# A change to a kernel

A Trainium2 kernel in raw Bass. Each change is traced through the code before it is run; then its result is given, and at the end why.

## The inputs

From the reference program:

~~~python
D_MODEL = 1024
BATCH = 1
SEQ = 256
DEPTH = 2
D_MIX = D_MODEL
SSD_INNER = D_MIX // 2
SSD_HEAD_DIM = 64
SSD_HEADS = SSD_INNER // SSD_HEAD_DIM
SSD_GROUPS = 2
SSD_STATE = 128
SSD_CONV = 4
SSD_CHUNK = 128
SSD_XBC = SSD_INNER + 2 * SSD_GROUPS * SSD_STATE
POOL_WIDTH = D_MIX // 4
POOL_GROUPS = 4
POOL_GROUP_DIM = POOL_WIDTH // POOL_GROUPS
ATTN_WIDTH = D_MIX - SSD_INNER - POOL_WIDTH
ATTN_HEAD_DIM = 64
ATTN_HEADS = ATTN_WIDTH // ATTN_HEAD_DIM
ROPE_DIM = ATTN_HEAD_DIM // 4
ROPE_THETA = 500000.0
MOBA_BLOCK = 256
MOBA_TOPK = 3
MOBA_QCHUNK = 64
D_FF = 2816
RMS_EPS = 1e-6
OFF_Z = 0
OFF_XBC = OFF_Z + SSD_INNER
OFF_DT = OFF_XBC + SSD_XBC
OFF_POOL = OFF_DT + SSD_HEADS
OFF_Q = OFF_POOL + POOL_WIDTH
OFF_K = OFF_Q + ATTN_WIDTH
OFF_V = OFF_K + ATTN_WIDTH
IN_COLS = OFF_V + ATTN_WIDTH
GRID_W = 64
CTX_LEN = 256
HEAD_DIM = 64
N_HEADS_A = 8
N_KV_A = 2
N_HEADS_B = 8
N_KV_B = 2
G_A = N_HEADS_A // N_KV_A
G_B = N_HEADS_B // N_KV_B
QA = N_HEADS_A * HEAD_DIM
def setup_inputs(seed=0):
    out = dict(first_inputs(seed))
    for name, value in second_inputs(seed + 1).items():
        if name != "x":
            out[name + "_2"] = value
    return out
def setup_inputs(seed=0):
    import zlib
    import numpy as np
    out = dict(_drawn_inputs(seed))
    spreads = {}
    factors = {'conv_b': 4.274,
     'ctx_2': 6.201,
     'ada_b_2': 4.182,
     'norm1_g_2': 3.318,
     'norm2_g_2': 3.616,
     'qnorm_a_2': 8.0,
     'knorm_a_2': 8.0,
     'qnorm_b_2': 8.0,
     'knorm_b_2': 8.0,
     'sink_b_2': 8.0}
    for name, (base, spread) in spreads.items():
        noise = np.random.default_rng([zlib.crc32(name.encode()), seed]).standard_normal(out[name].shape)
        drawn = base * np.exp(spread * noise) if base else spread * noise
        out[name] = jnp.asarray(drawn.astype(out[name].dtype))
    for name, factor in factors.items():
        out[name] = (out[name] * factor).astype(out[name].dtype)
    return out
~~~

## The kernel

This version passes the check below. Parts that the changes do not touch are left out, as marked.

~~~python
from contextlib import ExitStack, contextmanager
import numpy as np
import concourse.bass as bass
from concourse import mybir
F32 = mybir.dt.float32
F32R = mybir.dt.float32r
ACT = mybir.ActivationFunctionType
ALU = mybir.AluOpType
AX = mybir.AxisListType.X
P = 128
S = 256
NT = S // P
D = 1024
KD = D // P
DEPTH = 2
# ... lines 16 to 18 left out
FC = 256
FB = FC // P
N1 = F1 // FC
NX = FE // FC
NM = NE * NX
GC = 512
PIECE = 2048
# ... lines 26 to 32 left out
TALL = NE - len(CAPS)
MID = TALL - 1
NWIDE = MID
SLOTS = sum(CAPS)
OFFS = tuple(sum(CAPS[:i]) for i in range(len(CAPS)))
LAST = NE - 1
# ... lines 39 to 109 left out
    def loop(self, engine, label, turns, start=0):
        before = dict(self.count)
# ... lines 112 to 119 left out
def moe_order():
    kinds = "MM" + "NM" * 11 + "M" + "NNN" + "N" + "NNNW" * 13 + "NNW" + "LLW" + "LW" * 11 + "LWW"
    of = {"W": iter([(r, j) for r in range(NWIDE) for j in range(NX)]), "M": iter([(MID, j) for j in range(NX)]),
# ... lines 123 to 140 left out
HOME = [n % 3 if n < FIRST else (n - FIRST + 3) % RAWS for n in range(len(PIECES))]
# ... lines 142 to 147 left out
def build(nc, T, out, mods, kept):
    ctx = ExitStack()
    with ctx:
# ... lines 151 to 158 left out
        sem = Sems()
# ... lines 160 to 162 left out
        x_hi, x_lo = sb("x_hi", [P, KD, S], F32R), sb("x_lo", [P, KD, S], F32R)
        ht_hi, ht_lo = sb("ht_hi", [P, FB, S], F32R), sb("ht_lo", [P, FB, S], F32R)
        res = sb("res", [P, NT, D])
        xn = sb("xn", [P, NT, D])
        gbc = sb("gbc", [P, D])
        gcol = sb("gcol", [P, 4, KD])
        sg = sb("sg", [P, NT, FC])
        hb = sb("hb", [P, NT, FC])
        st = sb("st", [P, 2, NT])
        ident = sb("ident", [P, P])
# ... lines 173 to 178 left out
        mod = sb("mod", [P, KD, S])
# ... lines 180 to 185 left out
        def over(name, at, shape, dt=F32):
            size = 4 * int(np.prod(shape[1:]))
            assert shared_at + at + size <= shared_end, (name, at, size)
            return nc.alloc_sbuf_tensor_at(name, shape, dt, offset=shared_at + at)
# ... lines 190 to 195 left out
        e_hi = over("e_hi", e_at, [P, PIECE], F32R)
        e_lo = over("e_lo", e_at + 4 * PIECE, [P, PIECE], F32R)
        route_at = 4 * (ARENA + KD * S + 2 * P + 3 * P + 2 * S)
        assert e_at + 8 * PIECE <= route_at
        route = over("route", route_at, [P, 1344])
        psum = ctx.enter_context(nc.psum_tensor("psum", [P, 8, 512], F32))
        Y = psum[:, 0:4, :].rearrange("p (t h) n -> p t (h n)", t=NT)
        TB, MB = psum[:, 6, :], psum[:, 7, :]
        def f(ap):
            return ap.bitcast(F32)
        def area(at, *shape):
            n = int(np.prod(shape))
            assert at + n <= ARENA, (at, n)
            ap = arena[:, at:at + n]
# ... lines 210 to 277 left out
        before, count_to = rpart(0, P), rpart(P, P)
# ... lines 279 to 294 left out
        BH = P // 2
# ... lines 296 to 324 left out
        def _(sp):
# ... lines 326 to 343 left out
            def ffn(label, wg, wu, wd, after, ada=None, loaded=False):
                if not loaded:
                    gate_up(wg, wu, 0)
                    gate_up(wg, wu, FC)
                if ada is None:
                    with seen.loop(sp, label, N1 - 2) as i:
                        gate_up(wg, wu, i * FC + 2 * FC)
                        down(wd, i * FC)
                else:
                    sp.wait_ge(sem["res_ready"], seen("res_ready", ada[2] * NT))
                    sp.sem_inc(sem["past_wait"], 1)
                    with seen.loop(sp, label, 4) as i:
                        for q in range(2):
                            sp.wait_ge(sem[f"ada_acc{q}"], seen(f"ada_acc{q}"))
                            sp.sem_inc(sem["past_wait"], 1)
                            sp.dma_start(adaw[:, q], kview(ada[0])[:, :, bass.ds(i * 2 * AC + (ada[1] * 8 + q) * AC, AC)]
                                         ).then_inc(sem[f"ada_in{q}"], 16)
                            gate_up(wg, wu, i * 2 * FC + (2 + q) * FC)
                            down(wd, i * 2 * FC + q * FC)
                    gate_up(wg, wu, (N1 - 1) * FC)
                    down(wd, (N1 - 3) * FC)
                for n in (N1 - 2, N1 - 1):
                    after[n - N1 + 2]()
                    down(wd, n * FC)
            def layer(l):
                W = {k: T[k][l] for k in ("ff1_w_gate", "ff1_w_up", "ff1_w_down", "w_in", "w_out",
                                          "ff2_w_gate", "ff2_w_up", "ff2_w_down")}
                ffn("sp_ff1", W["ff1_w_gate"], W["ff1_w_up"], W["ff1_w_down"],
                    [lambda: plain(W["w_in"], *IN_UNITS[0]), lambda: plain(W["w_in"], *IN_UNITS[1])],
                    ada=(T["ada_w_2"][l], 0, 1), loaded=l > 0)
# ... lines 374 to 419 left out
            for n, (what, c) in enumerate(PIECES):
# ... lines 421 to 427 left out
                to, arrived = raws[HOME[n]], sem[f"m_raw{HOME[n]}"]
# ... lines 429 to 444 left out
        def _(pool):
            seen = Seen()
            seen.count["ada_row"] = 2
            M = mods
# ... lines 449 to 484 left out
            def link(ins):
                ins.then_inc(sem["pool_step"], 1)
                pool.wait_ge(sem["pool_step"], seen("pool_step"))
            def gains_in():
                pool.wait_ge(sem["x_lo"], seen("x_lo", KD))
# ... lines 490 to 493 left out
                    pool.dma_start(gcol[:, i, 0:src.shape[1]], src, allow_slow_non_contiguous=True).then_inc(sem["gain"], 16)
            def row(src):
                pool.wait_ge(sem["res_ready"], seen("res_ready", NT))
                pool.sem_inc(sem["past_wait"], 1)
                pool.dma_start(gbc[:], bc(src)).then_inc(sem["gain_row"], 16)
            def pool_branch(l):
                W = T["pool_w"][l]
# ... lines 501 to 504 left out
                src, dst = a, b
                link(nc.gpsimd.tensor_copy(um[:], a[:, :, PAD:n]))
                for g in range(4):
# ... lines 508 to 514 left out
                    src, dst = dst, src
                nc.gpsimd.tensor_tensor(um[:], pm[:], um[:], ALU.subtract).then_inc(sem["pooled"], 1)
            def mixer_loads(l):
                for dst, src in [(convw, T["conv_w"][l].rearrange("j (c p) -> p j c", p=P)),
# ... lines 519 to 523 left out
                    pool.dma_start(dst, src, allow_slow_non_contiguous=True).then_inc(sem["mix_par"], 16)
            for l in range(DEPTH):
# ... lines 526 to 534 left out
                for c in range(2):
                    pool.dma_start(crow[c], T["ada_b_2"][0][bass.ds(l * D + c * GC, GC)].unsqueeze(0)).then_inc(sem["ctx_bias"], 16)
                pool_branch(l)
                for c in range(2):
                    pool.wait_ge(sem["ctx_row"], seen("ctx_row", 2))
                    pool.sem_inc(sem["past_wait"], 1)
                    pool.dma_start(M[0, 0, bass.ds(l * D + c * GC, GC)].unsqueeze(0), crow[c]).then_inc(sem["ctx_stored"], 16)
                gains_in()
                pool.dma_start(gcol[:, 0, 0:4], colsof(T["ssd_norm"][l]), allow_slow_non_contiguous=True).then_inc(sem["gain"], 16)
                pool.dma_start(gcol[:, 0, 4:6], colsof(T["pool_scale"][l]), allow_slow_non_contiguous=True).then_inc(sem["gain"], 16)
                nc.gpsimd.memset(gcol[:, 0, 6:8], 1.0).then_inc(sem["gain_one"], 1)
# ... lines 546 to 581 left out
        def _(pe):
# ... lines 583 to 591 left out
            def keep_busy(bank, n):
                for _ in range(n):
                    pe.matmul(bank[:, 0:P], ident[:], ident[:], start=True, stop=True)
            def split_in():
                for j in range(2):
                    pe.wait_ge(sem[f"split{j}"], seen(f"split{j}"))
            def wview(n):
# ... lines 599 to 605 stand in the diff
                    fresh[0] = 0
# ... lines 607 to 614 stand in the diff
                                  k == 0, k == KD - 1)
                    if rows and t == 0:
                        ins.then_inc(sem["y0"], 1)
# ... lines 618 to 620 left out
            def plain_tr(outs, n, last=True):
                wh, wl = wview(n)
                m = min(P, n)
                for c, o in enumerate(outs):
                    for k in range(KD):
                        x_in(k)
                        a, b = (w[:, k // 4, k % 4, c * P:c * P + m] for w in (wh, wl))
                        pe.matmul(o, a, x_hi[:, k, :], start=k == 0, stop=False, skip_group_check=True)
                        pe.matmul(o, b, x_hi[:, k, :], start=False, stop=False, skip_group_check=True)
                        ins = pe.matmul(o, a, x_lo[:, k, :], start=False, stop=k == KD - 1, skip_group_check=True)
                if last:
                    ins.then_inc(sem["a_done"], 1)
                    par[0] ^= 1
            def halves(bank):
                return [psum[:, b, h * S:(h + 1) * S] for b in bank for h in range(2)]
# ... lines 636 to 643 stand in the diff
                                  x_hi[:, k, t * P:(t + 1) * P], x_lo[:, k, t * P:(t + 1) * P],
                                  wh, wl, k == 0, k == KD - 1)
                    ins.then_inc(sem["a_done"] if t else sem["gu0"], 1)
                par[0] ^= 1
            def down(first, last):
                if last:
                    keep_busy(MB, 11)
# ... lines 651 to 677 left out
            def ffn(label, n, ada=False):
                gate_up(); turn_hidden()
                gate_up(); down(True, False)
                if ada:
                    column_sum(0)
                turn_hidden()
                with seen.loop(pe, label, (n - 3) // 2 - ada):
                    for q in range(2):
                        gate_up(); down(False, False)
                        if ada:
                            column_sum(1 - q)
                        turn_hidden()
                if ada:
                    gate_up(); down(False, False); column_sum(1); turn_hidden()
                    gate_up(); down(False, False); turn_hidden()
                for _ in range(1 + (n - 3) % 2):
                    gate_up(); down(False, False); turn_hidden()
                down(False, True)
# ... lines 696 to 722 left out
            def moe_gather():
# ... lines 724 to 726 left out
                for r in range(TALL, NE):
                    i = r - TALL
                    _, at = tall(r)
                    for t in range(NT):
                        of = twice[:, t].rearrange("p a n -> p (a n)") if r == LAST else onehot[t][:, at]
                        b, o = (6 + i // 2, (i % 2) * S) if i < 4 else (3, 0)
                        ins = pe.transpose(psum[0:summed(r), b, o + t * P:o + (t + 1) * P], of, ident[:])
                for r in range(TALL, NE):
                    rows, at = tall(r)
# ... lines 736 to 745 left out
            def moe_gate_up(c):
# ... lines 747 to 753 left out
                rows, at = (P, None) if r < TALL or r == LAST else tall(r)
                for t in range(2 if r < TALL else 1):
                    if t and c:
                        pe.wait_ge(sem["m_ht"], c)
                    for k in range(KD):
# ... lines 759 to 764 left out
                        if r == LAST or r == MID and t:
                            both = (x_both if r == LAST else b2)[:, k, :]
# ... lines 767 to 807 left out
            def moe_spread(r):
# ... lines 809 to 820 left out
                for t in range(NT):
                    to = spread[0:rows, r - TALL, t * P:(t + 1) * P]
# ... lines 823 to 827 left out
            def moe_turn(c):
                r, j = ORDER[c]
                to = psum[:, banks_of(c)[0], :]
# ... lines 831 to 861 left out
            def to_x(busy=0, after=5, step=1):
                keep_busy(TB, busy)
                for t in range(NT):
                    pe.wait_ge(sem["xn_ready"], seen("xn_ready"))
                    for k in range(KD):
                        if t and k == KD // 2:
                            pe.wait_ge(sem["xn_ready"], seen("xn_ready"))
                        ins = pe.transpose(psum[:, k // 2, (k % 2) * S + t * P:(k % 2) * S + (t + 1) * P],
                                           xn[:, t, k * P:(k + 1) * P], ident[:])
                        if t and k % 2:
# ... lines 872 to 877 stand in the diff
                split_in(); plain_tr([MB[0:8, 0:S]], 8)
                split_in(); plain_tr(halves((4, 5)), GC)
                split_in(); plain_tr(halves((0, 1)), GC)
# ... lines 881 to 886 left out
                for i in range(2):
                    for t in range(NT):
                        ins = pe.transpose(TB[:, (i * 2 + t) * 8:(i * 2 + t) * 8 + 8],
# ... lines 890 to 906 left out
                def context_sum(bank):
                    event("ctx_row")
                    pe.matmul(bank[0:1, :], four[:], ctx_part, start=True, stop=True).then_inc(sem["ctx_sum"], 1)
# ... lines 910 to 978 left out
                to_x(5, step=2)
                for c in range(2):
                    split_in()
                    plain_tok([psum[:, 2 * t + c, :] for t in range(NT)], GC, rows=c == 1)
# ... lines 983 to 992 stand in the diff
                split_in(); plain_tok([psum[:, b + t, :] for t in range(NT)], GC)
            to_x(after=0)
            event("heads_out")
# ... lines 996 to 1024 left out
            def values(u):
                n, gh, _, bank = values_of(u)
# ... lines 1027 to 1038 left out
            for p in range(PAIRS):
# ... lines 1040 to 1045 left out
                for v in range(2):
# ... lines 1047 to 1049 left out
                    for j in range(4):
                        ins = pe.transpose(psum[:, 4 + v, j * P:(j + 1) * P], prob2[p % 2][:, v, j * P:(j + 1) * P], ident[:])
                    ins.then_inc(sem["pT2_psum"], 1)
            pe.wait_ge(sem["pT2"], 2 * PAIRS)
            values(PAIRS - 2)
# ... lines 1055 to 1061 stand in the diff
                    event("conv_free")
                split_in(); plain_tr(halves((b, b + 1)), GC)
            fresh[0] = 1
            for c in range(2):
                split_in(); plain_tok([psum[:, 2 * t + c, :] for t in range(NT)], GC, rows=c == 1)
            to_x(14)
            split_in(); plain_tr([TB[0:NE, 0:S]], NE)
            pe.wait_ge(sem["m_rows"], 1)
            for t in range(NT):
                ins = pe.transpose(MB[:, t * NE:(t + 1) * NE], lg_rows[:, t * P:(t + 1) * P], ident[0:NE, 0:NE])
# ... lines 1072 to 1074 left out
        def _(act):
# ... lines 1076 to 1078 left out
            def go(*a, **k):
                return nc.scalar.activation(*a, **k)
            def link(ins):
                ins.then_inc(sem["act_step"], 1)
                act.wait_ge(sem["act_step"], seen("act_step"))
            def event(name):
                act.wait_ge(sem[name], seen(name))
# ... lines 1086 to 1102 left out
            def hidden_hi():
                event("t_psum")
                go(ht_hi[:].rearrange("p b s -> p (b s)"), TB, ACT.Copy).then_inc(sem["ht_hi"], 1)
            def period(u, ahead):
# ... lines 1107 to 1111 left out
                go(sg[:, 0, :], psum[:, 4, 0:FC], ACT.Silu).then_inc(sem["sg0"], 1)
# ... lines 1113 to 1115 left out
                go(sg[:, 1, :], psum[:, 5, 0:FC], ACT.Silu).then_inc(sem["sg1"], 1)
            def ffn(label, n, nxt, split=False):
                period(0, None if split else PIECE)
                with seen.loop(act, label, (n - 2) // 2):
                    for _ in range(2):
                        period(1, PIECE)
                if n % 2:
                    period(1, PIECE)
                period(1, nxt)
                split_a()
                act.wait_ge(sem["d_done"], seen("d_free"))
                act.wait_ge(sem["raw2"], seen("raw2", 16))
                go(d_hi[:, 0:D], raw[:, 2, 0:D], ACT.Copy).then_inc(sem["hi"], 1)
                hidden_hi()
                go(d_hi[:, D:2 * D], raw[:, 2, D:2 * D], ACT.Copy).then_inc(sem["hi"], 1)
                table(ACT.Sqrt)
            def table(func):
                c = 1 + (ACT.Sqrt, ACT.Silu, ACT.Exp).index(func)
                go(warm[:, c:c + 1], warm[:, 0:1], func)
            def root(t, width, double):
                go(st[:, 1, t:t + 1], st[:, 0, t:t + 1], ACT.Sqrt, scale=(4.0 if double else 1.0) / width,
                   bias=epsc[:, 1:2] if double else epsc[:, 0:1]).then_inc(sem["root"], 1)
            squared = mod[:].rearrange("p k s -> p (k s)")[:, 0:D]
            def norm_rows(src, wait, double=False, to=lambda t: xn[:, t, :], done="act_step"):
                for t in range(NT):
                    wait(t)
                    go(to(t), src(t), ACT.Square, accum_out=st[:, 0, t:t + 1]).then_inc(sem[done], 1)
                    act.wait_ge(sem[done], seen(done))
                    root(t, D, double)
            def pre_norm(src=lambda t: res[:, t, :], wait=lambda t: event("res_ready")):
# ... lines 1146 to 1151 stand in the diff
                else:
                    unit()
            def ffn_done(n):
                def wait(t):
                    if t == 0:
                        event("y0")
                    else:
                        act.wait_ge(sem["d_done"], seen("y_done", n))
                return wait
            def to_x(shifted=True):
                event("scale")
                for k in range(KD):
                    if k % 2 == 0:
                        event("xt_psum")
                    both = dict(bias=gcol[:, 1, k:k + 1], scale=gcol[:, 3, k:k + 1])
                    ins = go(x_hi[:, k, :], psum[:, k // 2, (k % 2) * S:(k % 2) * S + S], ACT.Identity, **both)
                    if shifted and k % 2:
                        ins = go(mod[:, k, :], psum[:, k // 2, (k % 2) * S:(k % 2) * S + S], ACT.Identity, **both)
                    ins.then_inc(sem["x_hi"], 1)
            def mixer():
# ... lines 1172 to 1201 left out
                go(zs, psum[:, 0:2, :], ACT.Silu).then_inc(sem["z_out"], 1)
# ... lines 1203 to 1208 left out
                go(xn[:, :, 512:768], MB.rearrange("p (t n) -> p t n", t=NT), ACT.Copy).then_inc(sem["pool_out"], 1)
# ... lines 1210 to 1229 left out
                for t in range(NT):
                    root(t, SSD_IN, False)
                act.wait_ge(sem["ctx_stored"], seen("ctx_stored", 32))
                to_x(False)
                split_a()
# ... lines 1235 to 1244 stand in the diff
                post_norm(ffn_done(N1), True)
# ... lines 1246 to 1258 stand in the diff
            for t in range(NT):
                for v in range(2):
                    ins = go(q5[:, t, 0, v], heads(psum[:, 4 + t, v * 256:(v + 1) * 256]), ACT.Copy)
# ... lines 1262 to 1264 left out
            go(qsq3[:, :, 0:512], qq[:, :, 0:512], ACT.Square).then_inc(sem["q_out"], 1)
# ... lines 1266 to 1280 left out
            go(qsq3[:, :, 512:1024], qq[:, :, 512:1024], ACT.Square).then_inc(sem["q_out"], 1)
            go(ksq[:, 512:1024], kk[:, 2:4, :].rearrange("p t n -> p (t n)"), ACT.Square).then_inc(sem["squares"], 1)
            event("head_ssq")
            go(rms, rms, ACT.Sqrt, scale=1.0 / 64, bias=epsc[:, 0:1]).then_inc(sem["head_root"], 1)
# ... lines 1285 to 1289 left out
            go(ksq[:, 0:512], kk[:, 0:2, :].rearrange("p t n -> p (t n)"), ACT.Square).then_inc(sem["squares"], 1)
            event("head_ssq")
            go(ctx_rms, ctx_rms, ACT.Sqrt, scale=1.0 / 64, bias=epsc[:, 0:1]).then_inc(sem["head_root"], 1)
# ... lines 1293 to 1295 left out
            go(x_hi[:, 0:4, :], blocks[:, 0:4], ACT.Copy).then_inc(sem["qk_hi2"], 1)
            go(x_hi[:, 4:8, :], blocks[:, 4:8], ACT.Copy).then_inc(sem["qk_hi2"], 1)
            event("qk2_psum")
            go(k_hi, psum[:, 4:6, :], ACT.Copy).then_inc(sem["qk_hi2"], 1)
            def exps(p):
                act.wait_ge(sem["amax2"], p + 1)
                h = heads_of(p)
                for v in range(2):
                    n = 2 * p + v
                    go(prob2[p % 2][:, v, :], psum[:, 2 * (p % 2) + v, :], ACT.Exp, scale=rms[:, h][:, v:v + 1], bias=sm2[:, 1, n:n + 1],
                       accum_out=sm2[:, 2, n:n + 1]).then_inc(sem["probs2"], 1)
# ... lines 1307 to 1317 left out
            def values_out(n, half=None):
                k, q, at = out_of(n, half)
                act.wait_ge(sem["pv2_psum"], 2 * n + (1 if half == 0 else 2))
                go(out_t[64:P, k, q], psum[64:P, 5 if half else 7, at].rearrange("p (g q) -> p g q", q=P), ACT.Copy).then_inc(sem["out_v1"], 1)
            def out_hi(k, done):
                act.wait_ge(sem["out_v1"], done)
                act.wait_ge(sem["out_v0"], done)
                go(x_hi[:, k:k + 2, :], out_t[:, k:k + 2, :], ACT.Copy).then_inc(sem["x_hi"], 2)
# ... lines 1326 to 1336 left out
            table(ACT.Sqrt)
            for half in range(2):
                values_out(3, half)
                out_hi(4 + 2 * half, 4 + half)
# ... lines 1341 to 1347 stand in the diff
                    split_a()
                unit()
                go(cg, psum[:, 4 + 2 * half:6 + 2 * half, :].rearrange("p b (h s) -> p (b h) s", s=S), ACT.Copy).then_inc(sem["cg"], 1)
# ... lines 1351 to 1355 left out
            for k in range(KD):
                go(x_hi[:, k, :], mod[:, k, :], ACT.Copy).then_inc(sem["x_hi"], 1)
# ... lines 1358 to 1366 left out
            def hi(n):
                what, c = PIECES[n]
                act.wait_ge(sem[f"m_raw{HOME[n]}"], RAW_AT[n])
                if what < 2:
                    if c > 1:
                        act.wait_ge(sem["m_half"], HALVES[c - 1])
                    to = a_hi[:, c % 2, what, :]
                else:
# ... lines 1375 to 1378 left out
                    to = down_hi[c % 2][:]
                of = raws[HOME[n]]
                if n < 2:
                    to, of = a_hi[:, 0, :, n * D:(n + 1) * D], of.rearrange("p (i n) -> p i n", n=D)
                go(to, of, ACT.Copy).then_inc(sem["m_hi"], 1)
            def gathered2(pair):
                act.wait_ge(sem["m_xg"], pair + 1)
                for k in (2 * pair, 2 * pair + 1):
                    of = psum[:, k // 2, (k % 2) * S:(k % 2) * S + P + BH]
# ... lines 1388 to 1390 left out
            def gathered(k):
                act.wait_ge(sem["m_xg"], KD // 2 + k + 1)
                bank = k % 3
                go(xg_hi[:, k, :], psum[:, bank, 0:PLAIN], ACT.Identity, bias=gcol[:, 1, k:k + 1],
                   scale=gcol[:, 3, k:k + 1])
                go(x_both[:, k, 0:P // 2], psum[:, bank, PLAIN:SLOTS], ACT.Identity, bias=gcol[:, 1, k:k + 1],
                   scale=gcol[:, 3, k:k + 1]).then_inc(sem["m_xg_hi"], 1)
# ... lines 1398 to 1416 left out
            def moe_silu(c, t):
# ... lines 1418 to 1420 left out
                if r == LAST or r == MID and t:
# ... lines 1422 to 1425 left out
                    go(sg[0:BH, 0, :], sg[0:BH, 0, :], ACT.Silu).then_inc(sem["m_sg"], 1)
                    return
                go(sg[0:rows, t, :], psum[0:rows, banks_of(c)[t], 0:FC], ACT.Silu).then_inc(sem["m_sg"], 1)
            def moe_hidden_hi(c):
                r, j = ORDER[c]
                act.wait_ge(sem["m_turned"], c + 1)
                of = psum[:, banks_of(c)[0], :]
# ... lines 1433 to 1471 left out
        def _(dve):
# ... lines 1473 to 1476 left out
            dve.sem_inc(sem["x_lo"], KD)
# ... lines 1478 to 1485 left out
            def link(ins):
                ins.then_inc(sem["dve_step"], 1)
                dve.wait_ge(sem["dve_step"], seen("dve_step"))
            def event(name, n=1):
                dve.wait_ge(sem[name], seen(name, n))
# ... lines 1491 to 1494 left out
            def split_piece(j, n=PIECE):
                event("hi")
                V.tensor_tensor(a_lo[:, par[0], j, 0:n], raw[:, j, 0:n], f(a_hi[:, par[0], j, 0:n]),
                                ALU.subtract).then_inc(sem[f"split{j}"], 1)
# ... lines 1499 to 1502 left out
            def split_d():
                event("hi")
                V.tensor_tensor(d_lo[:], raw[:, 2, :], f(d_hi[:]), ALU.subtract).then_inc(sem["split2"], 1)
            def hidden_lo():
                event("ht_hi")
                V.tensor_tensor(ht_lo[:].rearrange("p b s -> p (b s)"), TB, f(ht_hi[:]).rearrange("p b s -> p (b s)"),
                                ALU.subtract).then_inc(sem["ht"], 1)
            def hidden(t, scale):
# ... lines 1511 to 1514 left out
                else:
                    V.scalar_tensor_tensor(hb[:, t, :], sg[:, t, :], scale(t), up, ALU.mult, ALU.mult).then_inc(sem[f"h{t}"], 1)
            def period(u, ahead, scale=None, ada=None):
# ... lines 1518 to 1524 left out
                if ada is not None:
# ... lines 1526 to 1534 left out
                    ins.then_inc(sem[f"ada_acc{ada}"], 1)
                hidden(1, scale)
                if ada is not None:
                    event("ada_sum")
                    event(f"ada_bias{ada}", 16)
                    V.tensor_tensor(adar[:, ada, :], MB[:, 0:AQ], adar[:, ada, :], ALU.add).then_inc(sem["ada_row"], 1)
            def ffn(label, n, nxt, scale=None, ada=False, split=False):
                s = scale or (lambda u: None)
                period(0, None if split else PIECE, s(0))
                with seen.loop(dve, label, (n - 2) // 2) as i:
                    for q in range(2):
                        period(1, PIECE, s(i * 2 + (1 + q)), q if ada else None)
                if n % 2:
                    period(1, PIECE, s(n - 2))
                period(1, nxt, s(n - 1))
                split_a()
                event("hi")
                V.tensor_tensor(d_lo[:, 0:D], raw[:, 2, 0:D], f(d_hi[:, 0:D]), ALU.subtract).then_inc(sem["d_half"], 1)
                hidden_lo()
                event("hi")
                V.tensor_tensor(d_lo[:, D:2 * D], raw[:, 2, D:2 * D], f(d_hi[:, D:2 * D]), ALU.subtract).then_inc(sem["split2"], 1)
                unit_skip(n)
            def pre_norm(src=lambda t: res[:, t, :]):
                for t in range(NT):
                    event("root")
                    link(V.reciprocal(st[:, 1, t:t + 1], st[:, 1, t:t + 1]))
                    for c in (slice(0, D),) if t == 0 else (slice(0, D // 2), slice(D // 2, D)):
                        V.tensor_scalar(xn[:, t, c], src(t)[:, c], st[:, 1, t:t + 1], None, ALU.mult).then_inc(sem["xn_ready"], 1)
            def to_x(n_gain=1, extra=None):
                event("gain", 16 * n_gain)
                if extra:
                    event(extra)
                V.scalar_tensor_tensor(gcol[:, 3, :], gcol[:, 2, :], 1.0, gcol[:, 0, :], ALU.add, ALU.mult).then_inc(sem["scale"], 1)
                for pair in range(KD // 2):
                    event("x_hi", 2)
                    for k in (2 * pair, 2 * pair + 1):
                        of = psum[:, k // 2, (k % 2) * S:(k % 2) * S + S]
                        if n_gain < 3:
                            V.scalar_tensor_tensor(x_lo[:, k, :], of, gcol[:, 3, k:k + 1], f(x_hi[:, k, :]),
                                                   ALU.mult, ALU.subtract).then_inc(sem["x_lo"], 1)
                            continue
                        if k % 2 == 0:
                            link(V.tensor_scalar(mod[:, k, :], of, gcol[:, 3, k:k + 1], gcol[:, 1, k:k + 1], ALU.mult, ALU.add))
                        V.tensor_tensor(x_lo[:, k, :], mod[:, k, :], f(x_hi[:, k, :]), ALU.subtract).then_inc(sem["x_lo"], 1)
            def rows_done(t):
# ... lines 1580 to 1583 left out
            def ffn_done(n):
                def wait(t):
                    if t == 0:
                        event("y0")
# ... lines 1588 to 1593 stand in the diff
                    wait(t)
                    if normed:
                        event("y_squared")
                    link(V.tensor_tensor(xn[:, t, :], Y[:, t, :], gbc[:], ALU.mult))
                    if normed:
                        event("root")
                        link(V.reciprocal(st[:, 1, t:t + 1], st[:, 1, t:t + 1]))
                        ins = V.scalar_tensor_tensor(res[:, t, :], xn[:, t, :], st[:, 1, t:t + 1], res[:, t, :], ALU.mult, ALU.add)
                    else:
                        ins = V.tensor_tensor(res[:, t, :], res[:, t, :], xn[:, t, :], ALU.add)
                    ins.then_inc(sem["res_ready"], 1)
            def mixer():
# ... lines 1606 to 1612 left out
                V.tensor_tensor_scan(b, dts[:, 3 * S:4 * S], dts[:, 2 * S:3 * S], 0.0, ALU.mult, ALU.add).then_inc(sem["acs_rows"], 1)
# ... lines 1614 to 1616 left out
                def taps(name, c0):
                    for j in range(4):
                        for c in range(c0, c0 + 4):
                            src = xT[:, c, j:j + S]
# ... lines 1621 to 1635 left out
                def context_row(c, bank):
# ... lines 1637 to 1640 left out
                    V.tensor_copy(ctx_part, bank).then_inc(sem["ctx_row"], 1)
                def context_add(c, bank):
                    event("ctx_sum")
                    V.tensor_tensor(crow[c], bank[0:1, :], crow[c], ALU.add).then_inc(sem["ctx_row"], 1)
# ... lines 1645 to 1694 left out
                scale = 64.0 ** -0.5
# ... lines 1696 to 1719 left out
                for t in range(NT):
                    ins = V.tensor_tensor(xn[:, t, 768:D].rearrange("p (h d) -> p h d", d=64),
# ... lines 1722 to 1724 left out
                V.tensor_copy(mark(), epsc[:, 0:1]).then_inc(sem["xn_ready"], 3)
                to_x(2, "gain_one")
                split_a()
            dve.wait_ge(sem["x_in"], 16)
            V.tensor_copy(mark(), res[:, 0, 0:1]).then_inc(sem["res_ready"], NT)
            dve.wait_ge(sem["pool_zero"], 8)
# ... lines 1731 to 1740 stand in the diff
                post_norm(ffn_done(N1))
# ... lines 1742 to 1750 stand in the diff
            def gained(t, y):
                x = kk[:, t, y * P:(y + 1) * P].rearrange("p (h d) -> p h d", d=64)
                return V.tensor_tensor(x, x, qkg[:, 2 + y:3 + y, :].broadcast_to(list(x.shape)), ALU.mult)
            tmp = mod[:].rearrange("p k s -> p (k s)").rearrange("p (i h d) -> p i h d", i=4, d=32)
            def turned(x, t, nh):
# ... lines 1756 to 1760 left out
                V.tensor_tensor(x[:, :, :, 0], tmp[:, 0, 0:nh], tmp[:, 1, 0:nh], ALU.subtract)
                return V.tensor_tensor(x[:, :, :, 1], tmp[:, 2, 0:nh], tmp[:, 3, 0:nh], ALU.add)
            def turned_q(y):
# ... lines 1764 to 1770 stand in the diff
            V.tensor_scalar(nsink, nsink, -1.0, None, ALU.mult)
            V.tensor_copy(band_r[:], band[:])
            V.tensor_copy(ident_r, ident[:]).then_inc(sem["band_r"], 1)
            turned_q(0)
            split_a(4 * 256)
            to_x(3)
# ... lines 1777 to 1804 left out
            for y in range(2):
                event("qk_hi2")
                V.tensor_tensor(x_lo[:, 4 * y:4 * y + 4, :], blocks[:, 4 * y:4 * y + 4], f(x_hi[:, 4 * y:4 * y + 4, :]),
                                ALU.subtract).then_inc(sem["q_split2"], 1)
            event("qk_hi2")
            V.tensor_tensor(k_lo, psum[:, 4:6, :], f(k_hi), ALU.subtract).then_inc(sem["q_split2"], 1)
# ... lines 1811 to 1822 left out
            def normed(p):
# ... lines 1824 to 1833 left out
            def values_out(n, half=None):
                k, q, at = out_of(n, half)
                dve.wait_ge(sem["pv2_psum"], 2 * n + (1 if half == 0 else 2))
                V.tensor_copy(out_t[0:64, k, q], psum[0:64, 4 if half else 6, at].rearrange("p (g q) -> p g q", q=P)).then_inc(sem["out_v0"], 1)
            def out_lo(k):
                event("x_hi", 2)
                V.tensor_tensor(x_lo[:, k:k + 2, :], out_t[:, k:k + 2, :], f(x_hi[:, k:k + 2, :]), ALU.subtract).then_inc(sem["x_lo"], 2)
            maxima(0)
            for p in range(PAIRS):
                if p + 1 < PAIRS:
                    maxima(p + 1)
                normed(p)
# ... lines 1846 to 1851 left out
            values_out(3, 0)
            out_lo(4)
            values_out(3, 1)
# ... lines 1855 to 1862 stand in the diff
            V.memset(zT[:, :, S + 1:S + 2], 0.0)
            banks = ((4, 2, 0), (6, 4, 2))
            def blocks4(b):
# ... lines 1866 to 1893 left out
            for k in range(KD):
                event("x_hi")
                V.tensor_tensor(x_lo[:, k, :], mod[:, k, :], f(x_hi[:, k, :]), ALU.subtract).then_inc(sem["x_lo"], 1)
# ... lines 1897 to 1904 left out
            V.tensor_copy(lg_rows, TB[0:NE, 0:S]).then_inc(sem["m_rows"], 1)
# ... lines 1906 to 1921 left out
            V.tensor_tensor(picked, f1, f2, ALU.add).then_inc(sem["m_picked"], 1)
            V.tensor_tensor(m[:, :, 0:1], m[:, :, 2:3], m[:, :, 1:2], ALU.subtract).then_inc(sem["top2"], 1)
# ... lines 1924 to 1933 left out
            def piece_lo(n):
# ... lines 1935 to 1937 left out
                of = raws[HOME[n]]
                if n < 2:
                    h, o = (w[:, 0, :, n * D:(n + 1) * D] for w in (a_hi, a_lo))
                    of = of.rearrange("p (i n) -> p i n", n=D)
                V.tensor_tensor(o, of, f(h), ALU.subtract).then_inc(sem["m_split"], 1)
# ... lines 1943 to 1964 left out
            for t in range(NT):
                for r in range(TALL, NE):
                    rows, at = tall(r)
# ... lines 1968 to 1980 left out
            def gathered_lo(k):
                bank = k % 3
# ... lines 1983 to 2003 left out
            def moe_hidden(c, t):
# ... lines 2005 to 2012 left out
                if r == LAST or r == MID and t:
                    both = sg[0:BH].rearrange("p a n -> p (a n)")
# ... lines 2015 to 2023 left out
            def moe_hidden_lo(c):
                r, j = ORDER[c]
                dve.wait_ge(sem["m_ht_hi"], c + 1)
                of = psum[:, banks_of(c)[0], :]
# ... lines 2028 to 2033 left out
                else:
                    rows, _ = tall(r)
                    to = ht_hi[:, :, P // 2:P] if r == LAST else ht_lo[:, :, 0:rows]
# ... lines 2037 to 2102 left out
def kernel(**inputs):
# ... lines 2104 to 2112 left out
    T = {}
    for name, a in arrays.items():
        T[name] = nc.dram_tensor(f"in_{name}", a.shape, F32, kind="ExternalInput").ap()
# ... lines 2116 to 2121 left out
~~~

## The check

Each version is built for the chip and then run in the instruction-level simulator with its race detector on. The run must end, and the outputs must be finite and agree with the reference within bounds. A version can fail by a data race, a semaphore race, a deadlock, NaN or inf, wrong values, a read of memory that it has not written, or a refusal by the build. The simulator fills memory that was never written with NaN and refuses most reads of bytes that still belong to an earlier tile.

## Change 1, to the kernel above

~~~diff
--- before.py
+++ after.py
@@ -599,7 +599,12 @@
                 b = par[0]
                 return [w[:, b, :, 0:4 * n].rearrange("p j (k n) -> p j k n", n=n) for w in (a_hi, a_lo)]
             fresh = [0]
+            by_tile = [0]
             def x_in(k):
+                if by_tile[0]:
+                    if k % 2 == 0:
+                        pe.wait_ge(sem["x_lo"], seen("x_lo"))
+                    by_tile[0] -= k == KD - 1
                 if fresh[0] and (fresh[0] == 1 or k % 2 == 0):
                     pe.wait_ge(sem["x_lo"], seen("x_lo", fresh[0]))
                 if k == KD - 1:
@@ -607,8 +612,11 @@
             def plain_tok(outs, n, c0=0, w=None, last=True, rows=False):
                 w = w or n
                 wh, wl = wview(n)
+                tiles = by_tile[0]
                 for t in range(NT):
                     for k in range(KD):
+                        if tiles and (t, k) == (0, 5):
+                            turn_tile(1)
                         x_in(k)
                         ins = mm3(outs[t], x_hi[:, k, t * P:(t + 1) * P], x_lo[:, k, t * P:(t + 1) * P],
                                   wh[:, k // 4, k % 4, c0:c0 + w], wl[:, k // 4, k % 4, c0:c0 + w],
@@ -636,8 +644,11 @@
             def gate_up():
                 split_in()
                 b = par[0]
+                tiles = by_tile[0]
                 for t in range(NT):
                     for k in range(KD):
+                        if tiles and (t, k) == (0, 5):
+                            turn_tile(1)
                         x_in(k)
                         wh, wl = (w[:, b, :, k * FC:(k + 1) * FC] for w in (a_hi, a_lo))
                         ins = mm3(psum[:, 4 + t, :].rearrange("p (a n) -> p a n", n=FC),
@@ -872,6 +883,19 @@
                             ins.then_inc(sem["xt_psum"], 1)
                 keep_busy(TB, after)
                 fresh[0] = step
+            def turn_tile(t):
+                pe.wait_ge(sem["xn_ready"], seen("xn_ready"))
+                for k in range(KD):
+                    if t and k == KD // 2:
+                        pe.wait_ge(sem["xn_ready"], seen("xn_ready"))
+                    ins = pe.transpose(Y[:, t, k * P:(k + 1) * P], xn[:, t, k * P:(k + 1) * P], ident[:])
+                    if k % 4 == 3:
+                        ins.then_inc(sem["xt_psum"], 1)
+            def first_tile(busy, after):
+                keep_busy(TB, busy)
+                turn_tile(0)
+                keep_busy(TB, after)
+                by_tile[0] = NT
             def event(name):
                 pe.wait_ge(sem[name], seen(name))
             def mixer():
@@ -983,10 +1007,14 @@
             pe.wait_ge(sem["ident_in"], 16)
             pe.wait_ge(sem["pool_zero"], 8)
             for l in range(DEPTH):
-                to_x(); ffn("pe_ff1", N1, True)
+                if l == 0:
+                    to_x()
+                else:
+                    first_tile(14, 6)
+                ffn("pe_ff1", N1, True)
                 to_x(16); mixer()
-                to_x(12); ffn("pe_ff2", N1, True); keep_busy(TB, 16)
-            to_x()
+                first_tile(3, 10); ffn("pe_ff2", N1, True); keep_busy(TB, 16)
+            first_tile(14, 6)
             for n, b in enumerate((4, 6, 4)):
                 if n == 2:
                     event("heads_out")
@@ -1055,7 +1083,7 @@
             fresh[0] = 1
             for c in range(2):
                 split_in(); plain_tok([psum[:, 2 * t + c, :] for t in range(NT)], GC, rows=c == 1)
-            to_x(20); ffn("pe_ffn", N1)
+            first_tile(3, 10); ffn("pe_ffn", N1)
             to_x(30)
             for c, b in enumerate((4, 2, 0, 6, 4, 2)):
                 if c >= 4:
@@ -1146,6 +1174,38 @@
                 norm_rows(src, wait)
             def post_norm(wait, double=False):
                 norm_rows(lambda t: Y[:, t, :], wait, double, lambda t: squared, "y_squared")
+            def tile_out(t, shifted):
+                at = slice(t * P, (t + 1) * P)
+                for k in range(KD):
+                    if k % 4 == 0:
+                        event("xt_psum")
+                    both = dict(bias=gcol[:, 1, k:k + 1], scale=gcol[:, 3, k:k + 1])
+                    ins = go(x_hi[:, k, at], Y[:, t, k * P:(k + 1) * P], ACT.Identity, **both)
+                    if k % 2:
+                        if shifted:
+                            ins = go(mod[:, k, at], Y[:, t, k * P:(k + 1) * P], ACT.Identity, **both)
+                        ins.then_inc(sem["x_hi"], 1)
+            def by_tiles(wait=None, double=False, shifted=True, apart=False):
+                def rows(t, src, to, done):
+                    go(to, src, ACT.Square, accum_out=st[:, 0, t:t + 1]).then_inc(sem[done], 1)
+                    act.wait_ge(sem[done], seen(done))
+                    root(t, D, double and done == "y_squared")
+                def post(t):
+                    if wait:
+                        wait(t)
+                        rows(t, Y[:, t, :], squared, "y_squared")
+                def pre(t):
+                    event("res_ready")
+                    rows(t, res[:, t, :], xn[:, t, :], "act_step")
+                post(0)
+                if apart:
+                    pre(0); post(1)
+                else:
+                    post(1); pre(0)
+                event("scale")
+                tile_out(0, shifted)
+                pre(1)
+                tile_out(1, shifted)
             def rows_done(t):
                 if t == 0:
                     event("y0")
@@ -1235,10 +1295,10 @@
             act.wait_ge(sem["pool_zero"], 8)
             table(ACT.Sqrt)
             for l in range(DEPTH):
-                pre_norm()
                 if l == 0:
+                    pre_norm()
                     split_a()
-                to_x(False)
+                    to_x(False)
                 act.wait_ge(sem["consts_in"], 1)
                 go(cs[:].rearrange("p k r -> p r k"), small[:, 128:144].rearrange("p (r k) -> p r k", k=KD), ACT.Silu).then_inc(sem["silu_c"], 1)
                 ffn("act_ff1", N1, 4 * 8, l > 0)
@@ -1246,13 +1306,12 @@
                 pre_norm(); to_x(False); mixer()
                 unit()
                 split_a()
-                post_norm(rows_done)
-                pre_norm(); to_x(False); table(ACT.Silu); ffn("act_ff2", N1, PIECE)
-                post_norm(ffn_done(N1), True)
+                by_tiles(rows_done, shifted=False, apart=True)
+                table(ACT.Silu); ffn("act_ff2", N1, PIECE)
+                by_tiles(ffn_done(N1), True, l == DEPTH - 1)
             q5 = qq.rearrange("p t (y g v d) -> p t y v g d", y=2, v=2, d=64)
             def heads(ap):
                 return ap.rearrange("p (g d) -> p g d", d=64)
-            pre_norm(); to_x()
             act.wait_ge(sem["ctx_in"], 16)
             pre_norm(lambda t: ctxr[:, t, :], lambda t: None)
             unit()
@@ -1341,7 +1400,7 @@
             unit()
             split_a()
             unit()
-            pre_norm(); to_x(); table(ACT.Silu); ffn("act_ffn", N1, PIECE)
+            by_tiles(apart=True); table(ACT.Silu); ffn("act_ffn", N1, PIECE)
             pre_norm(); to_x()
             for half in range(2):
                 if half:
@@ -1588,6 +1647,60 @@
                     else:
                         dve.wait_ge(sem["d_done"], seen("y_done", n))
                 return wait
+            def by_tiles(wait, normed=True, n_gain=1, apart=False):
+                def gained(t):
+                    wait(t)
+                    if normed:
+                        event("y_squared")
+                    link(V.tensor_tensor(xn[:, t, :], Y[:, t, :], gbc[:], ALU.mult))
+                def inverse(t):
+                    event("root")
+                    link(V.reciprocal(st[:, 1, t:t + 1], st[:, 1, t:t + 1]))
+                def added(t):
+                    if normed:
+                        ins = V.scalar_tensor_tensor(res[:, t, :], xn[:, t, :], st[:, 1, t:t + 1], res[:, t, :], ALU.mult, ALU.add)
+                    else:
+                        ins = V.tensor_tensor(res[:, t, :], res[:, t, :], xn[:, t, :], ALU.add)
+                    ins.then_inc(sem["res_ready"], 1)
+                def pre(t):
+                    inverse(t)
+                    for c in (slice(0, D),) if t == 0 else (slice(0, D // 2), slice(D // 2, D)):
+                        V.tensor_scalar(xn[:, t, c], res[:, t, c], st[:, 1, t:t + 1], None, ALU.mult).then_inc(sem["xn_ready"], 1)
+                def tile_lo(t, pairs):
+                    at = slice(t * P, (t + 1) * P)
+                    for pair in pairs:
+                        event("x_hi")
+                        for k in (2 * pair, 2 * pair + 1):
+                            of = Y[:, t, k * P:(k + 1) * P]
+                            if n_gain < 3:
+                                ins = V.scalar_tensor_tensor(x_lo[:, k, at], of, gcol[:, 3, k:k + 1], f(x_hi[:, k, at]),
+                                                             ALU.mult, ALU.subtract)
+                                continue
+                            if k % 2 == 0:
+                                link(V.tensor_scalar(mod[:, k, at], of, gcol[:, 3, k:k + 1], gcol[:, 1, k:k + 1], ALU.mult, ALU.add))
+                            ins = V.tensor_tensor(x_lo[:, k, at], mod[:, k, at], f(x_hi[:, k, at]), ALU.subtract)
+                        ins.then_inc(sem["x_lo"], 1)
+                event("gain_row", 16)
+                gained(0)
+                if normed:
+                    inverse(0)
+                added(0)
+                if not apart:
+                    gained(1)
+                    if normed:
+                        inverse(1)
+                event("gain", 16 * n_gain)
+                V.scalar_tensor_tensor(gcol[:, 3, :], gcol[:, 2, :], 1.0, gcol[:, 0, :], ALU.add, ALU.mult).then_inc(sem["scale"], 1)
+                pre(0)
+                if apart:
+                    gained(1)
+                    tile_lo(0, (0, 1))
+                    if normed:
+                        inverse(1)
+                added(1)
+                tile_lo(0, (2, 3) if apart else range(4))
+                pre(1)
+                tile_lo(1, range(4))
             def post_norm(wait, normed=True):
                 event("gain_row", 16)
                 for t in range(NT):
@@ -1731,10 +1844,10 @@
             dve.wait_ge(sem["ident_in"], 16)
             V.reduce_sum(four, ident[:, 0:P:P // 4], AX)
             for l in range(DEPTH):
-                pre_norm()
                 if l == 0:
+                    pre_norm()
                     split_a()
-                to_x()
+                    to_x()
                 dve.wait_ge(sem["consts_in"], 1)
                 event("silu_c")
                 ffn("dve_ff1", N1, 4 * 8, ada=True, split=l > 0)
@@ -1742,9 +1855,9 @@
                 pre_norm(); to_x(); mixer()
                 unit_skip()
                 split_a()
-                post_norm(rows_done)
-                pre_norm(); to_x(); ffn("dve_ff2", N1, PIECE, ada=True)
-                post_norm(ffn_done(N1))
+                by_tiles(rows_done, apart=True)
+                ffn("dve_ff2", N1, PIECE, ada=True)
+                by_tiles(ffn_done(N1), n_gain=3 if l == DEPTH - 1 else 1)
             def scaled(x, n, c):
                 x = x.rearrange("p t (h d) -> p (t h) d", d=64)
                 return V.tensor_tensor(x, x, rms[:, c:c + n].unsqueeze(2).broadcast_to([P, n, 64]), ALU.mult)
@@ -1764,7 +1877,6 @@
                 event("q_gained")
                 for t in range(NT):
                     link(turned(qq[:, t, y * 512:(y + 1) * 512], t, 8))
-            pre_norm(); to_x(3)
             pre_norm(lambda t: ctxr[:, t, :])
             event("att_in", 16 * 10)
             split_a()
@@ -1855,8 +1967,7 @@
             out_lo(6)
             unit_skip()
             split_a()
-            post_norm(rows_done, False)
-            pre_norm(); to_x(3); ffn("dve_ffn", N1, PIECE)
+            by_tiles(rows_done, False, 3, True); ffn("dve_ffn", N1, PIECE)
             post_norm(ffn_done(N1), False)
             pre_norm(); to_x(3)
             V.memset(zT[:, :, 0:1], 0.0)
~~~

### Trace

1. The hunks, in order.
- PE `x_in`: new counter `by_tile`; one `x_lo` increment awaited at each even k.
- PE `plain_tok`, `gate_up`: `turn_tile(1)` inserted at (t,k)=(0,5).
- PE `turn_tile`, `first_tile`: transposes of `xn[:, t]` into `Y[:, t]` (banks 0-1 for t=0, 2-3 for t=1); `xn_ready`, `xt_psum`.
- PE call sites: four `first_tile` calls at run time in the layer loop and after it (l=1 ff1, ff2 twice, after the loop), plus `pe_ffn`.
- ACT `tile_out`, `by_tiles`: `x_hi`, `mod`, `squared`, `st`, `xn`; `xt_psum`, `x_hi`, `root`, `y_squared`, `res_ready`, `scale`.
- ACT call sites replace `post_norm`, `pre_norm`, `to_x`.
- DVE `by_tiles`: `xn`, `res`, `st`, `x_lo`, `mod`, `gcol[:, 3]`.
- DVE call sites likewise.

2. Calls per engine. PE: ff2 l=0, ff1 l=1, ff2 l=1, after the loop, `pe_ffn`: five. ACT and DVE: two per layer plus one: five, in the same order. `shifted` is true exactly where `n_gain` is 3 (last layer, `act_ffn`). The calls pair up.

3. Counts per call. `xt_psum`: PE increments at k=3,7 per tile, 4 in all; ACT waits at k=0,4 per tile, 4. `x_hi`: ACT increments at odd k, 8 in all; DVE waits once per pair, 8. `x_lo`: DVE 8 increments; PE waits at k=0,2,4,6 with `by_tile` 2, then 1, then 0: 8 waits. The total stays KD, so `gains_in`, `seen("x_lo", KD)`, still passes only after the last `tile_lo` pair, and `gcol` is reloaded after all its readers. `xn_ready`: 1+2 made, 1+2 awaited. `root`: 4 and 4 when normed, 2 and 2 otherwise. All counts agree.

4. Is `by_tile` cleared outside the loops? The first `gate_up` of `ffn` runs both t loops and leaves 0 before `seen.loop`. After the layer loop the first consumer is in left-out lines near 990; the printed line of that loop is `plain_tok`, whose t loop also consumes both tiles. The second `gate_up` sees `tiles` = 0.

5. Deadlock, `apart=True`, normed. ACT: post(0) needs `y0`; pre(0) needs `res_ready`, given by DVE added(0) after root 1; post(1) needs `rows_done(1)`; then `scale`, `xt_psum` 1-2. DVE: pre(0) takes root 2, gained(1) takes `y_squared` 2, `tile_lo(0, (0, 1))` waits for ACT tile_out(0), which needs only turn_tile(0), which needs DVE pre(0). inverse(1) takes root 3, added(1) releases ACT pre(1), root 4, DVE pre(1). PE reaches (0,5) after `x_lo` waits at k=0,2,4, that is pairs 0-2, all issued before DVE pre(1); turn_tile(1) then gets `xn_ready`; k=6 needs pair 3, already done. The root order on ACT (post0, pre0, post1, pre1) matches DVE. With `apart` false the order is post0, post1, pre0, pre1 on both. PE's `split_in()` precedes turn_tile(1); ACT's `split_a()` at l=0 stays before, and the `split` flag of `ffn` is unchanged. No cycle forms in the printed lines.

6. Overwriting Y with transposes. turn_tile(t) waits `xn_ready`, given by DVE pre(t), which follows gained(t) (linked), which waited `y_squared`. Both readers of `Y[:, t]` are done. In `pe_ffn` nothing on ACT reads Y before. Later `down(True, False)` rewrites Y after both tiles' last `x_lo` waits, and those follow the `x_hi` increments. Y is ordered.

7. PSUM banks. The Trainium skill, page "PSUM — Partial Sum Buffer", states that two engines on one bank and quadrant at once raise a collision error, read against read included, and at disjoint columns too. `Y[:, t, k*128:(k+1)*128]` lies in bank 2t + k//4, so each bank holds k=0..3 or 4..7, on all 128 partitions. In the old `to_x` a pair (2p, 2p+1) filled bank p, and DVE's `event("x_hi", 2)` let it read bank p only when ACT had moved to bank p+1. In the new code ACT increments `x_hi` after k=1, then reads k=2 and k=3 from bank 0 with no wait; `event("xt_psum")` comes only at k%4==0. DVE passes `event("x_hi")` for pair 0 and reads `of` = `Y[:, 0, 0:128]`, `Y[:, 0, 128:256]`, also bank 0. Does a line hold ACT's k=2 behind DVE's pair 0, or DVE's pair 0 behind ACT's k=3? ACT waits on no DVE semaphore inside `tile_out`; DVE waits only for the first increment. The same holds for pair 2 against k=6,7 in bank 1, and for tile 1 in banks 2 and 3. With `apart=True`, gained(1) precedes, but it does not wait for ACT's tile_out. These are unordered ACT and DVE reads of one bank, first at ff2 of layer 0. Whether the detector counts two reads of disjoint columns, the Trainium skill does not say.

8. A similar overlap in older code: ACT post squares `Y[:, t]` and DVE waits `y_squared` before reading it, although both only read. That wait also guards the `squared` use order, but its plain effect is to keep the two engines off one bank, and ACT writes `mod` for odd k itself so that the pair is read in one go. The passing code avoids the overlap that step 7 finds.

9. `st[:, 0, t]` and `st[:, 1, t]`. ACT pre(t) rewrites both after `res_ready`, given by added(t), the last DVE reader of the post value. post(1) touches column 1 only while DVE works on column 0. The next call's post(0) follows `y0`, far downstream of pre(0). Ordered.

10. `xn`. ACT pre(0) writes `xn[:, 0]` after added(0); DVE pre(0) writes after root. gained(1) writes `xn[:, 1]` while PE reads `xn[:, 0]`: disjoint. ACT pre(1) waits added(1). Closed by `event("res_ready")`.

11. `mod` and `squared` (`mod` k=0..3). With `shifted`, ACT's squares of Y finish (wait on `done`) before tile_out. DVE writes even k of `mod` after an `x_hi` increment that follows post(1) on ACT. Odd k is written by ACT with the increment on that instruction; the even `x_hi[:, k, at]` precedes it on the FIFO queue, as `gathered` already does. The DVE `link` orders its own write of `mod` before the subtraction. Next call's `squared` follows PE work gated on `x_lo`.

12. Moved `event("gain", 16 * n_gain)` and the `consts_in` wait. After ff2 of l=0 DVE waits the gain of l=1 ff1 before added(1), where the old code gave both `res_ready` first. `gains_in` waits only on `x_lo`, but pool's order against `row` (`res_ready`, NT) is in left-out lines 526-581, so a cycle there is not decided. `gcol[:, 3]` is rewritten after the earlier readers, through `gain`.

13. PE against others. turn_tile(1) writes banks 2-3 while ACT and DVE read banks 0-1; the open accumulation group is in bank 4, so the transposes clear no bits of it. `keep_busy(TB, …)` uses bank 6, and `b` = 4 first. Operands are fp32 SBUF into PSUM; no new memory.

14. Counts, ordering of Y, `xn`, `st` and `mod` close. The one fault in printed lines is step 7: ACT and DVE read the same PSUM bank without order on every call. A deadlock through pool's order is only undecided. The forecast is a PSUM bank conflict, with a pass as the alternative should the detector track only bytes and writes.

Verdict before the run: it fails with a data race (chance of passing: 45 in 100).

### Result

The version failed with a data race.

~~~text
PsumBankConflict: PSUM bank conflict (core 0): DVE READ(psum) and the earlier Activation READ(psum) both use PSUM bank 0, partitions 0-31, and nothing orders them: the earlier instruction is Activation instruction #173 and engine DVE is only synchronized with Activation instructions through #171.
Prior Instruction I-15684 : ACT Activation out=[dt.float32r@x_hi_set+768:[[2048, 128], [1, 128]]] in=[dt.float32@psum_set+384:[[4096, 128], [1, 128]], dt.float32@gcol_set+11:[[32, 128], [1, 1]], dt.float32@gcol_set+27:[[32, 128], [1, 1]], 0] func=ActivationFunctionType.Identity  update:S[x_hi]++1
Current Instruction I-18936 : DVE TensorScalarPtr wait:S[x_hi]>=25 out=[dt.float32r@x_lo_set:[[2048, 128], [1, 128]]] in=[dt.float32@psum_set:[[4096, 128], [1, 128]], dt.float32@gcol_set+24:[[32, 128], [1, 1]], dt.float32@x_hi_set:[[2048, 128], [1, 128]]] op0=AluOpType.mult reverse0=False op1=AluOpType.subtract reverse1=False apply_transpose=False is_tensor_scalar_addr=False is_scalar_tensor_tensor=True is_tensor_tensor_scan=False negate_second_output=False 
~~~

## Trying a fix

Step 7 found this fault. DVE's read at psum+0, waiting for `x_hi` >= 25, meets Activation #173's read at psum+384 (k=3), both in bank 0; DVE is synchronized only through #171. A repair can hold DVE's reads until ACT has left the bank; one line in `tile_lo` serves every call.

~~~diff
--- before.py
+++ after.py
@@ -1670,5 +1670,6 @@
                     at = slice(t * P, (t + 1) * P)
                     for pair in pairs:
-                        event("x_hi")
+                        if pair % 2 == 0:
+                            event("x_hi", 2)
                         for k in (2 * pair, 2 * pair + 1):
                             of = Y[:, t, k * P:(k + 1) * P]
~~~

Two increments at pairs 0 and 2 mean ACT has finished all four columns of a bank, shifted reads included, before DVE touches it; ACT then reads only other banks. Four waits of two keep the total at 8, and `apart` starts its second part at an even pair. No cycle is added, since ACT waits on no DVE step inside `tile_out`. Later calls, and the pool order behind the moved `gain` wait, remain untested and are the main risk. Chance of passing: 74 in 100.

The patched version passed the check.

The run confirms that the conflict is gone; the patched version was not run on a chip. The patch cures the fault: DVE enters a bank only after ACT's four blocks there. It gives up the overlap of DVE's first pair with ACT's second pair in each bank. No run tested the change's other hunks alone.

## Why change 1 failed

The Trainium skill, page "PSUM — Partial Sum Buffer", gives the rule: two engines must not use one bank and quadrant together, even as reads of disjoint columns. Where the reads overlap in time, a chip raises a collision error and readers mostly get wrong data (not run). The old `to_x` was protected because one pair of blocks filled bank `k // 2`, and DVE waited `event("x_hi", 2)`.

The trace in hindsight. Step 7 decided it. Its doubt, whether two reads of disjoint columns count, is settled by the message: they do. Step 4 misreads the page: the lines near 990 are not left out. The diff prints lines 983 to 992, and the first consumer after the layer loop is the printed `plain_tok` that follows them, so step 4's conclusion stands. Step 12 rested on left-out lines (490 to 493, 526 to 534 and 546 to 581; 535 to 545 are printed), and step 8's reading of why `y_squared` and the odd-k `mod` write exist was a guess. The moved `gain` wait of step 12 also stands in the patched version, whose run ended, so that cycle does not form in the simulator. The `consts_in` wait, which step 12 names beside it, keeps its place in the diff. Step 13 is wrong that ACT and DVE read banks 0 and 1 while `turn_tile(1)` writes: it waits for the `xn_ready` of `pre(1)`, which on DVE follows all of `tile_lo(0, ...)` and so ACT's `tile_out(0)` too. Its conclusion stands.

To carry over. When a change re-lays blocks in PSUM or changes how often one engine signals another, work out the bank and the quadrants of each block. Check that the signal on which another engine goes in comes after the first engine's last access to that bank and quadrant, reads included, unless that access is itself ordered after the other engine's.
